# A change to a kernel

A Trainium2 kernel in raw Bass. Each change is traced through the code before it is run; then its result is given, and at the end why.

## The inputs

From the reference program:

~~~python
D_MODEL = 1024
BATCH = 1
SEQ = 512
DEPTH = 1
GRID_W = 64
CTX_LEN = 256
N_MIXERS = 2
N_CONV_LAYERS = (DEPTH + N_MIXERS - 1) // N_MIXERS
N_DELTA_LAYERS = DEPTH // N_MIXERS
CONV_WIDTH = 31
DN_HEADS = 8
DN_HEAD_DIM = D_MODEL // DN_HEADS
DN_SHORT_CONV = 5
DN_CHUNK = 64
N_DIRS = 2
DN_QKV = 3 * D_MODEL
DN_IN = 4 * D_MODEL + 2 * N_DIRS * DN_HEADS
FFN_HIDDEN = 4 * D_MODEL
EPS = 1e-6
DEPTH_2 = 2
N_DIFF_HEADS = 6
DIFF_HEAD_DIM = 64
DIFF_V_DIM = 2 * DIFF_HEAD_DIM
N_FOURIER_GROUPS = 4
FOURIER_GROUP_DIM = 64
ATTN_QK_W = N_DIFF_HEADS * 2 * DIFF_HEAD_DIM
ATTN_V_W = N_DIFF_HEADS * DIFF_V_DIM
FOURIER_W = N_FOURIER_GROUPS * FOURIER_GROUP_DIM
EVEN_IN_W = 2 * ATTN_QK_W + ATTN_V_W + FOURIER_W
EVEN_MIX_W = ATTN_V_W + FOURIER_W
CONV_K = 3
N_EXPERTS = 16
EC_CAPACITY_FACTOR = 2
D_EXPERT = 1024
ROPE_BASE = 10000.0
Q_BLOCK = 128
N_EVEN = (DEPTH_2 + 1) // 2
N_ODD = DEPTH_2 // 2
_drawn_inputs = setup_inputs
def setup_inputs(seed=0):
    out = dict(first_inputs(seed))
    for name, value in second_inputs(seed + 1).items():
        if name != "x":
            out[name + "_2"] = value
    return out
def setup_inputs(seed=0):
    import zlib
    import numpy as np
    out = dict(_drawn_inputs(seed))
    spreads = {}
    factors = {'norm1_g': 8.0,
     'norm2_g': 4.751,
     'conv_b_pw1': 8.0,
     'conv_b_dw': 6.403,
     'conv_ln_g': 8.0,
     'conv_ln_b': 8.0,
     'conv_b_pw2': 6.919,
     'norm_mix_2': 4.344,
     'norm_ffn_2': 5.709,
     'attn_q_norm_2': 8.0,
     'attn_k_norm_2': 8.0,
     'lam_q2_2': 3.125,
     'lam_k2_2': 2.686,
     'attn_subln_2': 8.0}
    for name, (base, spread) in spreads.items():
        noise = np.random.default_rng([zlib.crc32(name.encode()), seed]).standard_normal(out[name].shape)
        drawn = base * np.exp(spread * noise) if base else spread * noise
        out[name] = __import__('jax').numpy.asarray(drawn.astype(out[name].dtype))
    for name, factor in factors.items():
        out[name] = (out[name] * factor).astype(out[name].dtype)
    return out
~~~

## The kernel

This version passes the check below. Parts that the changes do not touch are left out, as marked.

~~~python
from contextlib import ExitStack
import numpy as np
import concourse.bass as bass
from concourse import mybir
F32 = mybir.dt.float32
ALU = mybir.AluOpType
ACT = mybir.ActivationFunctionType
AX = mybir.AxisListType
P = 128
D = 1024
DT = D // P
N = 512
NT = N // P
# ... lines 14 to 16 left out
SEGS = 8
SEG = 64
TAPS = 31
# ... lines 20 to 25 left out
HD = 64
# ... lines 27 to 30 left out
H = N // 2
# ... lines 32 to 39 left out
MOD_SUMS = {3: (3, 1), 4: (3, 2), 5: (4, 1), 6: (5, 1), 7: (6, 1), 8: (7, 1), 9: (8, 1)}
# ... lines 41 to 51 left out
COL = {}
# ... lines 53 to 60 left out
    COL[_n] = _at
    _at += _w
VEC_ROWS = [128, 123, 48 + 2 * TAPS, 128, 128, TAPS]
KCOL = {}
# ... lines 65 to 69 left out
KW = _at
K_FIRST = KCOL["upto"][0]
# ... lines 72 to 85 left out
    row, col = np.arange(N) // 64, np.arange(N) % 64
# ... lines 87 to 101 left out
def block_kernel(nc, A, out):
    def blk(w, r0, c0):
        return w[r0:r0 + D, c0:c0 + N].rearrange("(k p) n -> p k n", p=P)
    mods = [A["w_mod"][0], A["ada_w_2"][0], A["ada_w_2"][1]]
# ... lines 106 to 112 left out
    def add(src, release, slot=None):
        n = len(stream)
        stream.append((src, n % RING if slot is None else slot))
        owner_release.append(release)
        return n
    def add_mod(rnd):
        a, part = divmod(rnd, 3)
        return [add(mods[a][256 * b:256 * b + 256, 2048 * part:2048 * part + 2048].rearrange("(k p) n -> p k n", p=P),
# ... lines 121 to 127 stand in the diff
        if j == 0:
            T_TAPS = tiles(["dve"])
        if j % 2:
            T_CV[j - 1] = tiles(["act"])
    T_CV[DT - 1] = tiles(["act"])
    pw1_rows = A["conv_w_pw1"][0].rearrange("(k p) n -> p k n", p=P)
# ... lines 134 to 139 stand in the diff
    B_PW2 = [add(blk(A["conv_w_pw2"][0], 0, b * N), ("tile_done", T_PW2 + 4 * b + 4)) for b in range(2)]
# ... lines 141 to 145 left out
    for kind, i in MLP_LOADS:
# ... lines 147 to 153 left out
                release = ("tile_done", T_W2[half] + 4 * nh + 3) if kq else ("w2_half", 2 * half + nh + 1)
            B_W[i] = add(src, release, 2 + i % 2)
        else:
            rnd, q = 3 + i // 4, i % 4
            B_MOD.setdefault(rnd, []).append(add(blk(mods[rnd // 3], 0, (rnd % 3) * 2048 + q * N), ("mod_part", i + 1),
                                                 4 + i % 2))
    T_C = tiles(["act"] * 4)
# ... lines 161 to 180 left out
    FIRST = len(stream)
# ... lines 182 to 184 left out
    T_H, T_AFF, T_POS, T_LG = {}, {}, {}, {}
# ... lines 186 to 192 left out
    for part, half in UNITS:
# ... lines 194 to 201 left out
    SECOND = len(stream)
# ... lines 203 to 223 left out
    with ExitStack() as ctx:
        def sb(name, shape, dt=F32):
            return ctx.enter_context(nc.sbuf_tensor(name, shape, dt))
        S = {}
# ... lines 228 to 230 left out
        psum = ctx.enter_context(nc.psum_tensor("psum", [P, 8, 512], F32))
        STAT, MISC = 6, 7
        SCATTER = (6, 7, 4)
        ring = sb("ring", [P, RING * BLK])
        xT = sb("xT", [P, DT, N])
        hT = sb("hT", [P, DT, N])
        arena = sb("arena", [P, 12288])
        K = sb("K", [P, KW])
        vecT = sb("vecT", [P, 5 * P + TAPS])
        cpad = sb("cpad", [P, DT, 32])
        mod_rows = sb("mod_rows", [P, N])
        mod_raw = sb("mod_raw", [P, 9, 2, 16])
        modv = sb("modv", [P, 4, 48])
        gain = sb("gain", [P, 8, DT])
        gain1 = sb("gain1", [P, DT])
        sq = sb("sq", [P, 2, N])
        rms = sb("rms", [P, N])
        rstd = sb("rstd", [P, N])
# ... lines 249 to 254 stand in the diff
        gqk = sb("gqk", [P, 3])
        g_row = sb("g_row", [P, 2, HD])
        qk_ms = sb("qk_ms", [P, 15, 8])
# ... lines 258 to 269 left out
        ident, upto = const("ident"), const("upto")
# ... lines 271 to 282 left out
        def carve(base, at, *shape):
            n = int(np.prod(shape))
            v = base[:, at:at + n]
            if len(shape) == 2:
                v = v.rearrange("p (a b) -> p a b", a=shape[0])
            if len(shape) == 3:
                v = v.rearrange("p (a b c) -> p a b c", a=shape[0], b=shape[1])
            return v
# ... lines 291 to 298 left out
        x_tok = hT[:, :, :].rearrange("p a b -> p (a b)").rearrange("p (t d) -> p t d", t=NT)
# ... lines 300 to 315 left out
        x_ms, x_rms, x_inv = (carve(ntok, 16 + 8 * m, 2, NT) for m in range(3))
# ... lines 317 to 368 left out
        out_tok = carve(arena, 0, NT, D)
        def quarters(half):
            return half.rearrange("s (k p) -> s p k", k=4)
# ... lines 372 to 378 stand in the diff
            "sq_ready", "sq_used", "rms_ready", "scaled", "h_ready",
# ... lines 380 to 393 left out
        FREE = {"act": S["act_free"], "dve": S["dve_free"]}
        def emptied(t0):
            return lambda j: (FREE[tile_free[t0 + j][0]], tile_free[t0 + j][1])
# ... lines 397 to 435 left out
        def arrived(eng, n):
# ... lines 437 to 444 stand in the diff
        HALF_ORDER = [(j, half) for js, half in ((0, 0), (0, 1), (4, 1), (4, 0)) for j in range(js, js + 4)]
        SUMMED = {NORM2: DT - 1, FFN0: DT - 1, MIX1: 5, FFN1: 4}
        ROUTED = (FFN0, FFN1)
        ROUTE_GAIN = (4, 6)
        ROUTE_MOD = (1, 3)
# ... lines 450 to 453 left out
        def _(sp):
# ... lines 455 to 507 left out
                sp.wait_ge(S["tile_done"], (T_U[len(UNITS) - 1] if layer else T_WO + 4) + 4)
# ... lines 509 to 548 left out
            def load_small():
                for m, name in enumerate(("lam_q1_2", "lam_k1_2", "lam_q2_2", "lam_k2_2")):
                    sp.dma_start(lam_in[:, m, :], A[name][0].partition_broadcast(P)).then_inc(S["small_in"], 16)
                for m, name in enumerate(("attn_q_norm_2", "attn_k_norm_2")):
                    sp.dma_start(g_row[:, m, :], A[name][0].partition_broadcast(P)).then_inc(S["small_in"], 16)
                for layer in range(2):
# ... lines 555 to 561 stand in the diff
                    sp.dma_start(K[:, K_FIRST:K_LAST], A["const_k"][:, K_FIRST:K_LAST]).then_inc(S["const_rest"], 16)
                    load_taps()
                if n == 12:
                    load_small()
                if n == B_IN[1]:
                    sp.wait_ge(S["mlp_part"], 22 + 12 + 5 + 3)
                    sp.dma_start(ctx_tok[:, :, :], A["ctx_2"][0].rearrange("(t p) d -> p t d", p=P))\
                        .then_inc(S["ctx_in"], 16)
# ... lines 570 to 583 left out
        def _(pool):
            link_n = [0]
            def link(ins):
                link_n[0] += 1
                ins.then_inc(S["pool_link"], 1)
                pool.wait_ge(S["pool_link"], link_n[0])
            pool.memset(cpad[:, :, :], 0.0).then_inc(S["pads_zero"], 1)
            pool.memset(eps[:, :], EPS).then_inc(S["pads_zero"], 1)
            pool.memset(one[:, :], 1.0).then_inc(S["pads_zero"], 1)
            pool.memset(eps_v[:, :], EPS * P).then_inc(S["pads_zero"], 1)
            pool.memset(arena[:, 0:2 * UREP], 0.0).then_inc(S["pads_zero"], 1)
# ... lines 595 to 600 stand in the diff
                    ins = pool.tensor_tensor(modv[:, v, 16 * r:16 * r + 16], mod_raw[:, rnd, m, :], bias, ALU.add)
                    if v == slots[-1]:
                        ins.then_inc(S["mod_ready"], 1)
                    else:
                        link(ins)
                pool.wait_ge(S["mod_ready"], rnd + 1)
            def sum_squares(n, heads=False):
                for j in range(1, SUMMED[n]):
                    g = DT * n + j - (DT - SUMMED[MIX1] if n > MIX1 else 0)
                    pool.wait_ge(S["sq_ready"], g + 1)
                    if j == 1:
                        pool.wait_ge(S["scaled"], DT * SCALES[n])
# ... lines 613 to 615 left out
                            pool.wait_ge(S["o_ready"], HEADS)
                        pool.tensor_tensor(rms[:, :], sq[:, 0, :], sq[:, 1, :], ALU.add).then_inc(S["sq_used"], 2)
# ... lines 618 to 624 stand in the diff
                link(pool.tensor_scalar(gain1[:, :], modv[:, v, part:part + 8], 1.0, None, ALU.add))
                made.append(len(made) + 1)
# ... lines 627 to 633 stand in the diff
            pool.tensor_tensor(feature_w[:, :, 1], final_g, final_g, ALU.mult).then_inc(S["feature_w"], 1)
            pool.wait_ge(S["feature_w"], 2)
# ... lines 636 to 638 left out
            pool.wait_ge(S["const_rest"], 16)
            for m, j in enumerate(PE_CONV):
                if m >= 2:
# ... lines 642 to 648 stand in the diff
            mod_bias(2)
            made.append(len(made) + 1)
            pool.tensor_tensor(gain[:, 7, :], modv[:, 0, 16:24], vecT[:, COL["b_pw2"]:COL["b_pw2"] + 8], ALU.mult)\
                .then_inc(S["gains"], 1)
# ... lines 653 to 660 left out
                    pool.tensor_tensor(gain[:, 2, :], gain[:, 2, :], final_g, ALU.mult).then_inc(S["gains"], 1)
# ... lines 662 to 693 left out
            for m in range(2):
                pool.tensor_tensor(rope_cos[m], wave_cos, g_row[:, m, :].unsqueeze(1).to_broadcast([P, NT, HD]), ALU.mult)\
                    .then_inc(S["rope_tab"], 1)
                own, sin, g = (x.rearrange("p t (a b c) -> p t a b c", a=2, b=2) for x in
# ... lines 698 to 701 left out
            for layer in range(2):
                sum_squares(ROUTED[layer], layer == 0)
                if layer == 0:
# ... lines 705 to 710 stand in the diff
                rows(act, vec_rows[at:at + w, 0, :], A[name][0].rearrange("(r p) -> r p", p=P))
            for name, at in (("c_ctx_2", 16), ("final_g", 40)):
                rows(act, vec_rows[at:at + 8, 0, :], A[name].rearrange("(r p) -> r p", p=P))
# ... lines 714 to 723 left out
            def link(ins):
                link_n[0] += 1
                ins.then_inc(S["act_link"], 1)
                act.wait_ge(S["act_link"], link_n[0])
            def squares(n, src, ready, width=N, js=range(DT), order=None):
                for j in js:
                    g = DT * n + (j if order is None else order) - (DT - SUMMED[MIX1] if n > MIX1 else 0)
                    act.wait_ge(*ready(j))
                    if g >= 2:
                        act.wait_ge(S["sq_used"], g - 1)
# ... lines 734 to 741 stand in the diff
                for j in range(SUMMED[MIX1], DT):
                    act.wait_ge(*ready(j))
                    act.activation(late_sq[j - SUMMED[MIX1]], xT[:, j, :], ACT.Square).then_inc(S["late_sq"], 1)
            def token_root(n):
                if n == NORM2:
                    act.wait_ge(S["sq_used"], DT * NORM2 + DT)
                else:
                    act.wait_ge(S["n_ms"], 1)
                act.activation(n_tok[:, 0, :], psum[:, STAT, 0:NT], ACT.Sqrt, bias=eps[:, 0:1])\
                    .then_inc(S["rms_ready"], 1)
# ... lines 752 to 756 left out
            def shift(n, dst, bias, func=ACT.Identity):
                for j in range(DT):
                    act.wait_ge(S["scaled"], DT * SCALES[n] + j + 1)
                    act.activation(dst[:, j, :], dst[:, j, :], func, bias=bias[:, j:j + 1]).then_inc(S["h_ready"], 1)
            def mod_row(s):
                act.wait_ge(S["mod_row"], s + 1)
                act.activation(mod_rows[:, :], psum[:, MISC, :], ACT.Copy, scale=1.0 if s < 3 else float(P))\
                    .then_inc(S["mod_row_sb"], 1)
            def mod_turned(s):
                act.wait_ge(S["mod_turned"], s + 1)
                rnd, cond = MOD_SUMS.get(s, (s, 1))
                view = psum[:, MISC, :].rearrange("p (j q c) -> p q j c", j=4, q=4)
                act.activation(mod_raw[:, rnd, cond - 1, :].rearrange("p (q j) -> p q j", q=4), view[:, :, :, 0], ACT.Copy)\
# ... lines 770 to 784 stand in the diff
                    act.wait_ge(S["tile_done"], t + 1)
                    if j - 2 in PE_CONV:
                        act.wait_ge(S["u_ready"], PE_CONV.index(j - 2) + 1)
# ... lines 788 to 795 stand in the diff
                for r in (2, 3):
# ... lines 797 to 800 left out
            def conv_out(j):
                t = T_CV[j]
                act.wait_ge(S["tile_done"], t + 1)
                act.activation(cv[:, j, :], psum[:, t % 6, :], ACT.Identity,
                               bias=vecT[:, COL["b_dw"] + j:COL["b_dw"] + j + 1]).then_inc(FREE["act"], 1)
            for m in range(4):
# ... lines 807 to 812 stand in the diff
            mod_row(1)
# ... lines 814 to 817 left out
            act.activation(tmp[:, 0, :], psum[:, STAT, :], ACT.Copy).then_inc(S["mean_sb"], 1)
# ... lines 819 to 824 left out
            for j in range(DT):
                t = T_PW2 + j
                act.wait_ge(S["tile_done"], t + 1)
                if j >= 2:
                    act.wait_ge(S["x_pw2"], j - 1)
                act.activation(tmp[:, j % 2, :], psum[:, t % 6, :], ACT.Identity, bias=gain[:, 7, j:j + 1],
                               scale=modv[:, 0, 16 + j:17 + j]).then_inc(FREE["act"], 1)
# ... lines 832 to 865 left out
                    act.wait_ge(S["tile_done"], t + 2)
# ... lines 867 to 897 left out
            act.wait_ge(S["tile_done"], T_W1[1] + 16)
# ... lines 899 to 921 left out
                act.wait_ge(S["tile_done"], T_C + m + 1)
# ... lines 923 to 936 left out
                act.wait_ge(S["tile_done"], t + 1)
# ... lines 938 to 993 left out
                act.wait_ge(S["tile_done"], T_IC[3] + t + 1)
# ... lines 995 to 998 left out
            act.wait_ge(S["tile_done"], T_IU[3] + 2)
# ... lines 1000 to 1005 left out
                        act.wait_ge(S["tile_done"], T_F1 + 3)
# ... lines 1007 to 1009 left out
                    act.wait_ge(S["tile_done"], t + 1)
# ... lines 1011 to 1077 left out
                    act.wait_ge(S["tile_done"], t + 1)
# ... lines 1079 to 1137 left out
                    act.wait_ge(S["tile_done"], t + 2)
# ... lines 1139 to 1151 left out
        def _(pe):
# ... lines 1153 to 1157 left out
            def dense(t, w, col, src, kts, width=N, start=True, stop=True, ready=None):
                bank = psum[:, t % 6, :]
                for k in range(kts):
                    if ready is not None:
                        pe.wait_ge(*(ready(k) if callable(ready) else (S[ready[0]], ready[1] + k + 1)))
                    ins = pe.matmul(bank[:, 0:width], w[:, k, col:col + P], src(k), start=start and k == 0,
                                    stop=stop and k == kts - 1)
                return ins
# ... lines 1166 to 1172 left out
                ins.then_inc(S["tile_done"], 1)
            def norm_stat(n, width=N, js=range(DT)):
                for j in js:
                    if n and j == 0:
                        pe.wait_ge(S["rms_ready"], n)
                    g = DT * n + j
                    pe.wait_ge(S["sq_ready"], g + 1)
                    ins = pe.matmul(psum[:, STAT, 0:width], const("ones_d"), sq[:, g % 2, 0:width], start=j == 0,
                                    stop=j == DT - 1)
                    ins.then_inc(S["sq_used"], 1)
# ... lines 1183 to 1252 left out
                    ins.then_inc(S["tile_done"], 1)
            def x_stat(src, tile, tts, w, last=False):
                for m, tt in enumerate(tts):
# ... lines 1256 to 1259 left out
                    else:
                        ins = pe.matmul(at, src[:, P * m:P * m + P], feature_w[:, tile, :], start=False, stop=last,
                                        skip_group_check=True)
                return ins
            def x_widen(which):
                bank = (MISC, STAT)[which]
# ... lines 1266 to 1269 left out
            def router_shift(layer):
                pe.wait_ge(S["mod_ready"], 9)
                pe.wait_ge(S["small_in"], 16 * 8)
                for k in range(DT):
                    col = modv[:, ROUTE_MOD[layer], 24 + k:25 + k].to_broadcast([P, P])
# ... lines 1275 to 1280 left out
                for q in range(4):
                    for k in range(4):
                        ins = pe.matmul(psum[32 * q:32 * q + 32, MISC, 2 * E + 8 * k:2 * E + 8 * k + 8],
                                        ident.rearrange("p (m k) -> p k m", k=4)[:, k, :], affine[:, :, :, q],
# ... lines 1285 to 1294 stand in the diff
                    for q in range(4):
                        ins = pe.matmul(psum[32 * q:32 * q + 32, MISC, :], cpad[:, k, :], w[:, k % 2, q * N:(q + 1) * N],
                                        start=k == 0, stop=k == DT - 1, skip_group_check=True)
                ins.then_inc(S["mod_row"], 1)
            def mod_sum(s):
                rnd, cond = MOD_SUMS[s]
                pe.wait_ge(S["mod_raw_ready"], s)
                pe.wait_ge(S["mod_part"], 4 * (rnd - 2))
# ... lines 1303 to 1305 left out
                ins.then_inc(S["mod_row"], 1)
            def mod_turn(rnd):
                pe.wait_ge(S["mod_row_sb"], rnd + 1)
                for j in range(4):
                    ins = pe.transpose(psum[:, MISC, j * P:(j + 1) * P], mod_rows[:, j * P:(j + 1) * P], ident)
                ins.then_inc(S["mod_turned"], 1)
            for name in ("up_done", "down_half", "down_done", "gselT_done"):
# ... lines 1313 to 1332 stand in the diff
                bank = begin(t).rearrange("p (s w) -> p s w", s=SEGS)
# ... lines 1334 to 1336 left out
                for g in range(ROUNDS):
                    for c in range(SHIFTS):
                        ins = pe.matmul(bank[32 * c:32 * c + 32, :, :], taps[m % 2][:, g, c, :],
                                        u[:, c, :, SHIFTS * g:SHIFTS * g + SEG], start=g == 0, stop=g == ROUNDS - 1,
                                        skip_group_check=True)
                ins.then_inc(S["tile_done"], 1)
            def conv_mean(j):
# ... lines 1344 to 1347 left out
                return pe.matmul(psum[:, STAT, :], const("ones_d"), cv[:, j, :], start=j == 0, stop=j == DT - 1)
# ... lines 1349 to 1362 stand in the diff
                if m:
# ... lines 1364 to 1372 left out
            for j in range(DT):
# ... lines 1374 to 1378 left out
                dense(t, w, (j % 4) * P, lambda k: hT[:, k, :], DT,
                      ready=("h_ready", 8) if j == 0 else None).then_inc(S["tile_done"], 1)
# ... lines 1381 to 1413 left out
                product(t, s2, t2[0], True).then_inc(S["tile_done"], 1)
# ... lines 1415 to 1422 left out
                product(t + 1, w_quarter(slot, 1, 0), hT[:, 4:8, 0:H]).then_inc(S["tile_done"], 1)
# ... lines 1424 to 1427 left out
                product(t + 2, w_quarter(slot, 1, 1), t4[0]).then_inc(S["tile_done"], 1)
                after(at + 5)
                pe.wait_ge(S["mlp_read"], 2 * unit + 2)
                product(t + 3, s4, hT[:, 4:8, H:N]).then_inc(S["tile_done"], 1)
# ... lines 1432 to 1457 left out
                        ins.then_inc(S["tile_done"], 1)
# ... lines 1459 to 1471 left out
                        ins.then_inc(S["tile_done"], 1)
# ... lines 1473 to 1477 left out
                    product(t + 2, w_quarter(slots[kq], 1, 1), t4[kq]).then_inc(S["tile_done" if kq else "w2_half"], 1)
# ... lines 1479 to 1481 left out
                    product(t + 3, sums[kq][2], hid_quarter(kq, 1, 1)).then_inc(S["tile_done" if kq else "mlp_part"], 1)
# ... lines 1483 to 1499 left out
            ins.then_inc(S["x_ms"], 1)
            pe.wait_ge(S["ctx_scaled"], CT)
            for m in range(4):
                bank = begin(T_C + m)
                for i in range(2):
                    for t in range(CT):
                        ins = pe.transpose(bank[:, NC * i + P * t:NC * i + P * t + P],
# ... lines 1507 to 1513 stand in the diff
                pe.wait_ge(S["qk_roped"], roped)
                if n >= 2:
                    pe.wait_ge(S["qk_done"], n - 1)
                elif n == 0:
                    pe.wait_ge(S["scaled"], DT * SCALES[MIX0] + DT)
# ... lines 1519 to 1528 left out
            def in_context(b):
                w, t = arrived(pe, B_IN[b]), T_IC[b]
                for m in range(CT):
                    own = hcT[:, :, P * m:P * m + P]
# ... lines 1533 to 1539 left out
                        by_tokens(t + m, own, w).then_inc(S["tile_done"], 1)
                if b == 1:
                    ins.then_inc(S["tile_done"], 1)
# ... lines 1543 to 1560 left out
                in_product(t, in_h[1], s2, True).then_inc(S["tile_done"], 1)
# ... lines 1562 to 1567 left out
                in_product(t + 1, hT[:, 4:8, 0:H], w_quarter(slot, 1, 0)).then_inc(S["tile_done"], 1)
# ... lines 1569 to 1571 left out
                in_product(t + 2, in_h[3], w_quarter(slot, 1, 1)).then_inc(S["tile_done"], 1)
# ... lines 1573 to 1575 left out
                in_product(t + 3, hT[:, 4:8, H:N], s4).then_inc(S["tile_done"], 1)
# ... lines 1577 to 1584 left out
                ins.then_inc(S["tile_done"], 1)
# ... lines 1586 to 1589 left out
                ins.then_inc(S["tile_done"], 1)
# ... lines 1591 to 1597 left out
                ins.then_inc(S["tile_done"], 1)
# ... lines 1599 to 1601 left out
                by_tokens(T_Q + tt, hT[:, :, tt * P:(tt + 1) * P], w).then_inc(S["tile_done"], 1)
# ... lines 1603 to 1618 left out
                ins.then_inc(S["tile_done"], 1)
# ... lines 1620 to 1633 left out
                ins.then_inc(S["tile_done"], 1)
# ... lines 1635 to 1687 left out
                    ins.then_inc(S["tile_done"], 1)
# ... lines 1689 to 1754 left out
                ins.then_inc(S["tile_done"], 1)
# ... lines 1756 to 1921 left out
                product(t, wsum[(3 * u + 1) % 4], h2, True).then_inc(S["tile_done"], 1)
# ... lines 1923 to 1935 left out
                product(t + 1, w_quarter(slot, 1, 0), src[:, 4:8, 0:H]).then_inc(S["tile_done"], 1)
# ... lines 1937 to 1941 left out
                product(t + 2, w_quarter(slot, 1, 1), h4).then_inc(S["tile_done"], 1)
# ... lines 1943 to 1951 left out
                product(t + 3, wsum[(3 * u + 2) % 4], src[:, 4:8, H:N]).then_inc(S["tile_done"], 1)
# ... lines 1953 to 1966 left out
        def _(dve):
            link_n = [0]
            def link(ins):
                link_n[0] += 1
# ... lines 1971 to 1978 stand in the diff
                    dve.wait_ge(S["gains"], made)
                for j in range(DT):
                    ins = dve.scalar_tensor_tensor(out=dst[:, j, :], in0=src[:, j, :], scalar=gains[:, j:j + 1],
                                                   in1=rstd[:, 0:width], op0=ALU.mult, op1=ALU.mult)
                    ins.then_inc(S["scaled"], 1)
            def token_inverse(n):
                dve.wait_ge(S["rms_ready"], n + 1)
                dve.reciprocal(n_tok[:, 1, :], n_tok[:, 0, :]).then_inc(S["n_inv"], 1)
# ... lines 1987 to 2011 left out
            def vec(name, off=0):
                return vecT[:, COL[name] + off:COL[name] + off + 8]
            def add_to_x(t, g, j):
                dve.wait_ge(S["tile_done"], t + 1)
                dve.scalar_tensor_tensor(out=xT[:, j, :], in0=psum[:, t % 6, :], scalar=g[:, j:j + 1],
                                         in1=xT[:, j, :], op0=ALU.mult, op1=ALU.add).then_inc(FREE["dve"], 1)
            dve.memset(vec_rows[96:128, 4, 96:128], 0.0).then_inc(S["tap_pad"], 1)
            for name in ("a_ready", "y_dve", "acc_added"):
                dve.sem_inc(S[name], 1)
# ... lines 2021 to 2032 stand in the diff
                dve.wait_ge(*emptied(T_PW1[j])(1))
                if m >= 2:
                    dve.wait_ge(S["tile_done"], T_CV[PE_CONV[m - 2]] + 1)
# ... lines 2036 to 2062 left out
            dve.wait_ge(S["tile_done"], T_TAPS + 1)
            for g in range(2, 6):
                w = VEC_ROWS[g]
                ins = dve.tensor_copy(vecT[:, g * P:g * P + w], psum[:, T_TAPS % 6, (g - 2) * P:(g - 2) * P + w])
                if g < 5:
                    link(ins)
            ins.then_inc(FREE["dve"], 1)
# ... lines 2070 to 2075 stand in the diff
                else:
                    own_conv(j)
# ... lines 2078 to 2082 left out
            for j in range(DT):
                dve.wait_ge(FREE["act"], tile_free[T_PW2 + j][1])
                dve.tensor_tensor(xT[:, j, :], xT[:, j, :], tmp[:, j % 2, :], ALU.add).then_inc(S["x_pw2"], 1)
# ... lines 2086 to 2094 left out
            for m in range(2):
                dve.tensor_tensor_reduce(out=lam_pr[:, :], in0=lam_in[:, 2 * m, :], in1=lam_in[:, 2 * m + 1, :],
                                         scale=1.0, scalar=0.0, op0=ALU.mult, op1=ALU.add,
# ... lines 2098 to 2167 left out
                dve.wait_ge(S["tile_done"], t + 1)
# ... lines 2169 to 2187 left out
                dve.wait_ge(S["tile_done"], t + 3)
                dve.tensor_tensor(hid[:, 4 * v + 2:4 * v + 4, 0:H], um, bank_pair(t + 2), ALU.add).then_inc(FREE["dve"], 1)
                mod_steps(7 if unit == 0 else 2)
                dve.wait_ge(S["tile_done"], t + 4)
# ... lines 2192 to 2212 left out
                dve.wait_ge(S["tile_done"], t + 1)
# ... lines 2214 to 2229 left out
                dve.wait_ge(S["tile_done"], t + 2)
# ... lines 2231 to 2233 left out
                dve.wait_ge(S["tile_done"], t + 3)
# ... lines 2235 to 2252 left out
                dve.wait_ge(S["tile_done"], t + 4)
                gated_to_x(bank_pair(t + 3), 4 * nh, H, (None, FREE["dve"]))
            for half in range(2):
                for v in range(4):
                    w1_outputs(half, v)
# ... lines 2258 to 2272 stand in the diff
            dve.wait_ge(S["lam_exp"], 1)
            link(dve.tensor_tensor(lam[:, 4:5], lam[:, 3:4], lam[:, 2:3], ALU.subtract))
# ... lines 2275 to 2286 left out
                dve.wait_ge(S["tile_done"], T_IU[b])
# ... lines 2288 to 2341 left out
                dve.wait_ge(S["tile_done"], t + 1)
# ... lines 2343 to 2351 left out
                dve.wait_ge(S["tile_done"], t + 3)
# ... lines 2353 to 2358 left out
                dve.wait_ge(S["tile_done"], t + 4)
# ... lines 2360 to 2386 left out
            for kind, i, t in in_tiles:
                if kind == "f":
                    dve.wait_ge(S["tile_done"], t + 1)
# ... lines 2390 to 2392 left out
                    dve.tensor_tensor(f_odd[:, i, :], fT[:, i, 1:H], late, ALU.subtract).then_inc(S["f_folded"], 1)
# ... lines 2394 to 2400 stand in the diff
            dve.wait_ge(S["x_scaled"], DT)
            dve.wait_ge(S["tile_done"], T_F1 + 1)
            dve.tensor_copy(dft_cos, psum[:, T_F1 % 6, :].rearrange("p (a b) -> p a b", a=2)).then_inc(FREE["dve"], 1)
            dve.wait_ge(S["tile_done"], T_F1 + 2)
            dve.tensor_copy(dft_mid, psum[0:1, (T_F1 + 1) % 6, 0:H]).then_inc(FREE["dve"], 1)
            def token_waves_out(ft):
                dve.wait_ge(S["tile_done"], T_F2 + ft + 1)
# ... lines 2408 to 2483 left out
                dve.wait_ge(S["tile_done"], T_LG[layer] + 1)
# ... lines 2485 to 2495 left out
                dve.wait_ge(S["tile_done"], t + 1)
# ... lines 2497 to 2518 left out
                dve.wait_ge(S["tile_done"], t + 1)
# ... lines 2520 to 2627 left out
                dve.wait_ge(S["tile_done"], t + 1)
# ... lines 2629 to 2645 left out
                    dve.wait_ge(S["tile_done"], t + 2)
                    fold(z11, bank_pair(t + 1)).then_inc(FREE["dve"], 1)
                dve.wait_ge(S["tile_done"], t + 3)
# ... lines 2649 to 2652 left out
                dve.wait_ge(S["tile_done"], t + 4)
# ... lines 2654 to 2690 left out
                dve.wait_ge(S["tile_done"], t + 1)
# ... lines 2692 to 2703 left out
                dve.wait_ge(S["tile_done"], t + 2)
                out_to_x(bank_pair(t + 1), 4 * b, 0, FREE["dve"])
                dve.wait_ge(S["x_out"], 2 * b + 1)
                dve.wait_ge(S["tile_done"], t + 3)
# ... lines 2708 to 2710 left out
                dve.wait_ge(S["tile_done"], t + 4)
# ... lines 2712 to 2720 left out
                dve.wait_ge(S["tile_done"], t + 1)
# ... lines 2722 to 2731 left out
    const_k, dft_n = constants()
# ... lines 2733 to 2742 left out
~~~

## The check

Each version is built for the chip and then run in the instruction-level simulator with its race detector on. The run must end, and the outputs must be finite and agree with the reference within bounds. A version can fail by a data race, a semaphore race, a deadlock, NaN or inf, wrong values, a read of memory that it has not written, or a refusal by the build. The simulator fills memory that was never written with NaN and refuses most reads of bytes that still belong to an earlier tile.

## Change 1, to the kernel above

~~~diff
--- before.py
+++ after.py
@@ -121,7 +121,9 @@
                     ("mod_row", rnd + 1)) for b in range(4)]
     T_X = tiles(["dve"] * 8)
     T_V = tiles(["dve"])
-    B_MOD = {0: add_mod(0)}
+    B_MOD = {}
+    B_SCALE = [add(mods[0][512 * b:512 * b + 512, D:2 * D].rearrange("(k p) n -> p k n", p=P), ("row_raw", 1))
+               for b in range(2)]
     T_PW1, T_CV, B_PW1 = {}, {}, {}
     for j in range(DT):
         T_PW1[j] = tiles(["act"] * 2)
@@ -134,6 +136,9 @@
     for b in range(4):
         B_PW1[b] = add([pw1_rows[:, :, 256 * b + D * (1 - m):256 * b + D * (1 - m) + 256] for m in range(2)],
                        ("tile_done", T_PW1[2 * b + 1] + 2))
+        if b == 0:
+            B_MOD[0] = [add(mods[0][512 * m:512 * m + 512, 0:D].rearrange("(k p) n -> p k n", p=P), ("mod_row", 1))
+                        for m in range(2)]
     B_MOD[1] = add_mod(1)
     B_MOD[2] = add_mod(2)
     T_PW2 = tiles(["act"] * 8)
@@ -249,6 +254,8 @@
         tmp = sb("tmp", [P, 2, N])
         eps = sb("eps", [P, 1])
         n_tok = sb("n_tok", [P, 2, NT])
+        c_own = sb("c_own", [P, DT])
+        pw1_bias = sb("pw1_bias", [P, 4])
         ntok = sb("ntok", [P, 48])
         one = sb("one", [P, 1])
         eps_v = sb("eps_v", [P, 1])
@@ -372,7 +379,7 @@
         landed = [sem(f"landed{i}") for i in range(RING)]
         down_landed = sem("down_landed")
         for name in (
-            "vec_in", "taps_in", "x_in", "ctx_in", "const_in", "const_rest", "small_in", "stored",
+            "vec_in", "taps_in", "x_in", "c_own", "row_raw", "row_sb", "row_turned", "pw1_bias", "ctx_in", "const_in", "const_rest", "small_in", "stored",
             "tile_done", "act_free", "dve_free", "act_link", "dve_link", "pool_link", "pads_zero",
             "tap_pad", "taps_ready", "c_silu", "mod_part", "w2_half", "mod_row",
             "mod_row_sb", "mod_turned", "mod_raw_ready", "mod_ready",
@@ -437,8 +444,8 @@
             slot, value = landed_at[n]
             eng.wait_ge(landed[slot], value)
             return slot_like(slot, stream[n][0])
-        NORM1, LN, NORM2, FFN0, MIX1, FFN1 = range(6)
-        MIX0 = "mix0"
+        LN, NORM2, FFN0, MIX1, FFN1 = range(5)
+        NORM1, MIX0 = "norm1", "mix0"
         BIASED = {NORM1: 0, LN: 1, MIX0: 2}
         SCALES = {NORM1: 0, LN: 1, NORM2: 2, MIX0: 2, FFN0: 3, MIX1: 3, FFN1: 3}
         IN_HALVES = {NORM2: 0, MIX1: 1}
@@ -555,7 +562,6 @@
                     sp.dma_start(rw[:, layer, :, :], A["router_w_2"][layer].rearrange("(k p) e -> p k e", p=P))\
                         .then_inc(S["small_in"], 16)
             sp.dma_start(x_tok[:, :, :], A["x"][0].rearrange("(t p) d -> p t d", p=P)).then_inc(S["x_in"], 16)
-            sp.dma_start(K[:, 0:K_FIRST], A["const_k"][:, 0:K_FIRST]).then_inc(S["const_in"], 16)
             for n in range(FIRST):
                 load(n)
                 if n == 4:
@@ -595,6 +601,11 @@
             def mod_bias(rnd):
                 a, r = divmod(rnd, 3)
                 pool.wait_ge(S["mod_raw_ready"], rnd + 1 if rnd < 3 else rnd + 2)
+                if rnd == 0:
+                    link(pool.tensor_tensor(modv[:, 0, 0:8], mod_raw[:, 0, 0, 0:8], mod_raw[:, 0, 0, 8:16], ALU.add))
+                    pool.tensor_tensor(modv[:, 0, 0:8], modv[:, 0, 0:8], vecT[:, COL["b_mod0"]:COL["b_mod0"] + 8], ALU.add)\
+                        .then_inc(S["mod_ready"], 1)
+                    return
                 bias = vecT[:, COL[f"b_mod{a}"] + 16 * r:COL[f"b_mod{a}"] + 16 * r + 16]
                 slots = [1, 2] if rnd == 3 else [(0, 1, 3)[a]]
                 for m, v in enumerate(slots):
@@ -618,7 +629,7 @@
                     else:
                         pool.tensor_tensor(rms[:, :], rms[:, :], sq[:, g % 2, :], ALU.add).then_inc(S["sq_used"], 1)
                     pool.wait_ge(S["sq_used"], g + 1)
-            made = []
+            made = [1]
             def make_gain(n, v, part, g):
                 if made:
                     pool.wait_ge(S["gains"], made[-1])
@@ -627,7 +638,6 @@
                 pool.tensor_tensor(gain[:, n, :], gain1[:, :], vecT[:, COL[g[0]] + g[1]:COL[g[0]] + g[1] + 8],
                                    ALU.mult).then_inc(S["gains"], 1)
             mod_bias(0)
-            make_gain(0, 0, 8, ("norm1_g", 0))
             final_g = vecT[:, COL["final_g"]:COL["final_g"] + 8]
             pool.wait_ge(S["const_in"], 16)
             pool.tensor_copy(feature_w[:, :, 0], const("ones_d")[:, 0:DT]).then_inc(S["feature_w"], 1)
@@ -642,7 +652,7 @@
                     pool.wait_ge(S["tile_done"], T_CV[PE_CONV[m - 2]] + 1)
                 elif m == 0:
                     pool.wait_ge(*emptied(T_TAPS)(0))
-                    pool.wait_ge(S["sq_used"], DT)
+                    pool.wait_ge(S["x_ms"], 1)
                 w = w_dw[:, :, SHIFTS * j:SHIFTS * j + SHIFTS].unsqueeze(3).to_broadcast([P, ROUNDS, SHIFTS, 32])
                 pool.tensor_tensor(taps[m % 2], stack, w, ALU.mult).then_inc(S["taps_ready"], 1)
             mod_bias(1)
@@ -705,6 +715,8 @@
                     sum_squares(MIX1, True)
         @block.scalar
         def _(act):
+            act.dma_start(K[:, 0:K_FIRST], A["const_k"][:, 0:K_FIRST]).then_inc(S["const_in"], 16)
+            act.dma_start(c_own[:, :], A["c"][0].rearrange("(k p) -> p k", p=P)).then_inc(S["x_in"], 16)
             for name, at in (("c", 0), ("c_2", 8), ("norm2_g", 32), ("norm1_g", 24), ("conv_b_pw1", 48),
                              ("conv_b_dw", 64), ("conv_ln_g", 72), ("conv_ln_b", 80), ("conv_b_pw2", 88)):
                 w = A[name].shape[1] // P
@@ -734,8 +746,7 @@
                     act.activation(sq[:, g % 2, 0:width], src[:, j, :], ACT.Square).then_inc(S["sq_ready"], 1)
             def root(n, width=N):
                 act.wait_ge(S["sq_used"], DT * n + DT)
-                if n:
-                    act.wait_ge(S["scaled"], DT * SCALES[n])
+                act.wait_ge(S["scaled"], DT * SCALES[n])
                 act.activation(rms[:, 0:width], psum[:, STAT, 0:width], ACT.Sqrt, bias=eps[:, 0:1])\
                     .then_inc(S["rms_ready"], 1)
             def late_squares(ready):
@@ -770,15 +781,23 @@
                     .then_inc(S["mod_raw_ready"], 1)
             act.sem_inc(S["y_act"], 1)
             act.wait_ge(S["pads_zero"], 5)
-            squares(NORM1, xT, emptied(T_X))
-            root(NORM1)
+            act.wait_ge(S["x_in"], 32)
+            act.activation(cpad[:, :, 0], c_own[:, :], ACT.Silu).then_inc(S["c_own"], 1)
+            for t in range(NT):
+                ins = act.activation(carve(arena, 6656 + D * t, D), x_tok[:, t, :], ACT.Square,
+                                     accum_out=n_tok[:, 0, t:t + 1])
+            ins.then_inc(S["x_ms"], 1)
+            act.wait_ge(S["x_ms"], 1)
+            act.activation(n_tok[:, 0, :], n_tok[:, 0, :], ACT.Sqrt, scale=1.0 / D, bias=eps[:, 0:1]).then_inc(S["x_rms"], 1)
+            act.wait_ge(S["row_raw"], 1)
+            act.activation(mod_rows[:, :], psum[:, MISC, :], ACT.Copy).then_inc(S["row_sb"], 1)
             act.wait_ge(*emptied(T_V)(0))
-            act.activation(cpad[:, :, 0:3], vecT[:, 0:24].rearrange("p (i k) -> p k i", i=3), ACT.Silu)\
+            act.activation(cpad[:, :, 1:3], vecT[:, 8:24].rearrange("p (i k) -> p k i", i=2), ACT.Silu)\
                 .then_inc(S["c_silu"], 1)
             mod_row(0)
             mod_turned(0)
-            act.wait_ge(S["mod_ready"], 1)
-            shift(NORM1, hT, modv[:, 0, 0:8])
+            act.wait_ge(S["row_raw"], 2)
+            act.activation(mod_rows[:, 0:H], psum[:, STAT, 0:H], ACT.Copy).then_inc(S["row_sb"], 1)
             def pw1(j):
                 for m, dst in enumerate((glu_s, glu_a)):
                     t = T_PW1[j] + m
@@ -788,8 +807,12 @@
                     elif j >= 2:
                         act.wait_ge(S["u_own"], DVE_CONV.index(j - 2) + 1)
                     col = COL["b_pw1"] + (8 if m == 0 else 0) + j
+                    bias = vecT[:, col:col + 1]
+                    if j < 2:
+                        act.wait_ge(S["pw1_bias"], 1)
+                        bias = pw1_bias[:, 2 * m + j:2 * m + j + 1]
                     act.activation(dst[:, j % 2, :], psum[:, t % 6, :], ACT.Sigmoid if m == 0 else ACT.Identity,
-                                   bias=vecT[:, col:col + 1]).then_inc(FREE["act"], 1)
+                                   bias=bias).then_inc(FREE["act"], 1)
             def spread(m):
                 u = urep[m % 2]
                 act.wait_ge(S["u_base"], m + 1)
@@ -807,6 +830,9 @@
                 pw1(2 * m)
                 spread(m)
                 pw1(2 * m + 1)
+                if m == 0:
+                    act.wait_ge(S["mod_ready"], 1)
+                    shift(NORM1, hT, modv[:, 0, 0:8])
                 conv_out(2 * m)
                 if m == 3:
                     spread(4)
@@ -1285,10 +1311,7 @@
                                         start=True, stop=True, skip_group_check=True)
                 ins.then_inc(S["router_shift"], 1)
             def mod_gemv(rnd):
-                if rnd == 0:
-                    pe.wait_ge(S["c_silu"], 1)
-                else:
-                    pe.wait_ge(S["mod_raw_ready"], rnd)
+                pe.wait_ge(S["mod_raw_ready"], rnd)
                 for k in range(DT):
                     if k % 2 == 0:
                         w = arrived(pe, B_MOD[rnd][k // 2])
@@ -1313,20 +1336,51 @@
                 pe.sem_inc(S[name], 1)
             pe.wait_ge(S["const_in"], 16)
             pe.wait_ge(S["x_in"], 16)
+            def half_gemv(bs):
+                for k in range(4 * bs[0], 4 * bs[-1] + 4):
+                    w = arrived(pe, (B_SCALE, B_MOD[0])[len(bs) - 1][k // 4])
+                    for h in range(2):
+                        q = 2 * (k % 2) + h
+                        ins = pe.matmul(psum[32 * q:32 * q + 32, MISC, :], cpad[:, k, :], w[:, k % 4, h * N:(h + 1) * N],
+                                        start=k < 2, stop=k >= DT - 2, skip_group_check=True)
+                return ins
+            def turn_rows(n, js):
+                pe.wait_ge(S["row_sb"], n)
+                bank = (MISC, STAT)[n - 1]
+                for j in js:
+                    ins = pe.transpose(psum[:, bank, j * P:(j + 1) * P], mod_rows[:, j * P:(j + 1) * P], ident)
+                ins.then_inc(S["row_turned"], 1)
+            def shift_bias():
+                pe.wait_ge(S["mod_ready"], 1)
+                pe.wait_ge(S["scaled"], DT)
+                w = arrived(pe, B_PW1[0])
+                for k in range(DT):
+                    for m in range(2):
+                        q = 2 * (k % 2) + m
+                        ins = pe.matmul(psum[32 * q:32 * q + 32, STAT, 0:H], modv[:, 0, k:k + 1].to_broadcast([P, 32]),
+                                        w[m][:, k, :], start=k < 2, stop=k >= DT - 2, skip_group_check=True)
+                ins.then_inc(S["row_raw"], 1)
             for j in range(DT):
                 turn_tile(T_X + j, [(x_tok[:, t, j * P:(j + 1) * P], P) for t in range(NT)])
-            norm_stat(NORM1)
+                if j == 5:
+                    pe.wait_ge(S["c_own"], 1)
+                    half_gemv((0,))
+            pe.wait_ge(S["x_inv"], 1)
+            for tt in range(NT):
+                ins = pe.matmul(psum[:, STAT, tt * P:(tt + 1) * P], n_tok[:, 1, tt:tt + 1].to_broadcast([P, P]), ident,
+                                start=True, stop=True, skip_group_check=True)
+            ins.then_inc(S["x_wide"], 1)
             pe.wait_ge(S["vec_in"], 16 * N_VEC)
             turn_tile(T_V, [(vec_rows[0:VEC_ROWS[g], g, :], VEC_ROWS[g]) for g in (0, 1)])
-            mod_gemv(0)
-            mod_turn(0)
-            def pw1(j):
+            half_gemv((1,)).then_inc(S["row_raw"], 1)
+            turn_rows(1, range(4))
+            def pw1(j, ms=(0, 1)):
                 w = arrived(pe, B_PW1[j // 2])
-                for m in range(2):
+                for m in ms:
                     t = T_PW1[j] + m
                     begin(t)
-                    dense(t, w[m], (j % 2) * P, lambda k: hT[:, k, :], DT,
-                          ready=("h_ready", 0) if j == 0 and m == 0 else None).then_inc(S["tile_done"], 1)
+                    ready = ("scaled" if j == 0 else "h_ready", 0) if j in (0, 2) and m == 0 else None
+                    dense(t, w[m], (j % 2) * P, lambda k: hT[:, k, :], DT, ready=ready).then_inc(S["tile_done"], 1)
             def conv(j):
                 t, m = T_CV[j], PE_CONV.index(j)
                 u = urep[m % 2]
@@ -1349,14 +1403,23 @@
             for m in range(4):
                 pw1(2 * m)
                 if m == 0:
+                    pe.wait_ge(S["c_silu"], 1)
+                    pe.wait_ge(S["gains"], 1)
+                    half_gemv((0, 1)).then_inc(S["mod_row"], 1)
                     pe.wait_ge(S["taps_in"], 16 * N_TAPS)
                     pe.wait_ge(S["tap_pad"], 1)
                     turn_tile(T_TAPS, [(vec_rows[0:VEC_ROWS[g], g, :], VEC_ROWS[g]) for g in range(2, 6)])
+                    mod_turn(0)
+                    pw1(1, (0,))
+                    shift_bias()
+                    pw1(1, (1,))
+                    turn_rows(2, range(2))
                 if m == 2:
-                    pe.wait_ge(S["rms_ready"], 1)
+                    pe.wait_ge(S["pw1_bias"], 1)
                 if m >= 2:
                     conv_mean(2 * m - 3)
-                pw1(2 * m + 1)
+                if m:
+                    pw1(2 * m + 1)
                 conv(2 * m)
                 if m == 3:
                     mod_gemv(1)
@@ -1507,7 +1570,7 @@
                                            ctx_tok[:, t, (2 * m + i) * P:(2 * m + i + 1) * P], ident)
                 ins.then_inc(S["tile_done"], 1)
                 if m == 1:
-                    pe.wait_ge(S["x_inv"], 1)
+                    pe.wait_ge(S["x_inv"], 2)
                     x_widen(0)
             def turn_head(n):
                 roped, parts, dst, g = TURNS[n]
@@ -1971,8 +2034,7 @@
                 ins.then_inc(S["dve_link"], 1)
                 dve.wait_ge(S["dve_link"], link_n[0])
             def scale(n, src, dst, gains, width=N, made=0):
-                if n:
-                    dve.wait_ge(S["scaled"], DT * SCALES[n])
+                dve.wait_ge(S["scaled"], DT * SCALES[n])
                 dve.wait_ge(S["rms_ready"], n + 1)
                 link(dve.reciprocal(rstd[:, 0:width], rms[:, 0:width]))
                 if made:
@@ -2021,12 +2083,25 @@
             for j in range(DT):
                 dve.wait_ge(S["tile_done"], T_X + j + 1)
                 dve.tensor_copy(xT[:, j, :], psum[:, (T_X + j) % 6, :]).then_inc(FREE["dve"], 1)
+            dve.wait_ge(S["x_rms"], 1)
+            dve.reciprocal(n_tok[:, 1, :], n_tok[:, 0, :]).then_inc(S["x_inv"], 1)
             dve.wait_ge(S["tile_done"], T_V + 1)
             dve.tensor_copy(vecT[:, 0:P + VEC_ROWS[1]], psum[:, T_V % 6, 0:P + VEC_ROWS[1]]).then_inc(FREE["dve"], 1)
             dve.wait_ge(*emptied(T_V)(0))
             dve.tensor_copy(gqk[:, 1:2], vecT[:, COL["k_g"]:COL["k_g"] + 1])
             link(dve.tensor_scalar(gqk[:, 2:3], vecT[:, COL["subln"]:COL["subln"] + 1], 1.0 - LAM_INIT, None, ALU.mult))
-            scale(NORM1, xT, hT, gain[:, 0, :], made=1)
+            dve.wait_ge(S["row_turned"], 1)
+            part = psum[:, MISC, :].rearrange("p (j b h c) -> p b h j c", j=4, b=2, h=2)[:, :, :, :, 0]
+            scale_v = modv[:, 0, 8:16].rearrange("p (h j) -> p h j", h=2)
+            link(dve.tensor_tensor(scale_v, part[:, 0], vec("b_mod0", 8).rearrange("p (h j) -> p h j", h=2), ALU.add))
+            link(dve.tensor_tensor(scale_v, scale_v, part[:, 1], ALU.add))
+            dve.scalar_tensor_tensor(out=gain[:, 0, :], in0=modv[:, 0, 8:16], scalar=one[:, 0:1], in1=vec("norm1_g"),
+                                     op0=ALU.add, op1=ALU.mult).then_inc(S["gains"], 1)
+            dve.wait_ge(S["gains"], 1)
+            dve.wait_ge(S["x_wide"], 1)
+            for j in range(DT):
+                dve.scalar_tensor_tensor(out=hT[:, j, :], in0=xT[:, j, :], scalar=gain[:, 0, j:j + 1], in1=psum[:, STAT, :],
+                                         op0=ALU.mult, op1=ALU.mult).then_inc(S["scaled"], 1)
             def glu(j):
                 m = PE_CONV.index(j)
                 u = urep[m % 2]
@@ -2070,6 +2145,14 @@
             dve.wait_ge(*emptied(T_TAPS)(0))
             link(dve.memset(upad[:, :, 0:PAD], 0.0))
             link(dve.memset(upad[:, :, PAD + SEG:UPAD], 0.0))
+            dve.wait_ge(S["row_turned"], 2)
+            b_pw1 = vecT[:, COL["b_pw1"]:COL["b_pw1"] + 16].rearrange("p (m k) -> p m k", m=2)
+            part = psum[:, STAT, 0:H].rearrange("p (j b m c) -> p b m j c", j=2, b=2, m=2)[:, :, :, :, 0]
+            for m in range(2):
+                own = pw1_bias[:, 2 * m:2 * m + 2]
+                link(dve.tensor_tensor(own, part[:, 0, m], b_pw1[:, 1 - m, 0:2], ALU.add))
+                ins = dve.tensor_tensor(own, own, part[:, 1, m], ALU.add)
+            ins.then_inc(S["pw1_bias"], 1)
             for j in range(DT):
                 if j in PE_CONV:
                     glu(j)
@@ -2258,15 +2341,15 @@
                 for nh in range(2):
                     w2_outputs(half, nh)
             means = psum[:, STAT, 0:2 * NT].rearrange("p (t c) -> p c t", c=2)
-            dve.wait_ge(S["x_ms"], 1)
+            dve.wait_ge(S["x_ms"], 2)
             dve.tensor_scalar(x_ms[:, 1, :], means[:, 0, :], EPS, None, ALU.add).then_inc(S["x_ms_sb"], 1)
             dve.wait_ge(S["x_ms_sb"], 1)
             dve.scalar_tensor_tensor(out=x_ms[:, 0, :], in0=x_ms[:, 1, :], scalar=eps[:, 0:1], in1=means[:, 1, :],
                                      op0=ALU.mult, op1=ALU.add).then_inc(S["x_ms_sb"], 1)
-            dve.wait_ge(S["x_rms"], 1)
+            dve.wait_ge(S["x_rms"], 2)
             dve.reciprocal(x_inv, x_rms).then_inc(S["x_inv"], 1)
             dve.wait_ge(S["gains"], 9)
-            dve.wait_ge(S["x_wide"], 1)
+            dve.wait_ge(S["x_wide"], 2)
             for j in range(DT):
                 dve.scalar_tensor_tensor(out=hT[:, j, :], in0=xT[:, j, :], scalar=gain[:, 2, j:j + 1], in1=psum[:, MISC, :],
                                          op0=ALU.mult, op1=ALU.mult).then_inc(S["scaled"], 1)
@@ -2394,7 +2477,7 @@
                     dve.wait_ge(S["f_folded"], 3 * i + 2)
                     dve.tensor_tensor(fT[:, i, 1:H], fT[:, i, 1:H], late, ALU.add).then_inc(S["f_folded"], 1)
                     dve.nop().then_inc(FREE["dve"], 1)
-            dve.wait_ge(S["x_wide"], 2)
+            dve.wait_ge(S["x_wide"], 3)
             for j in range(DT):
                 dve.scalar_tensor_tensor(out=xT[:, j, :], in0=xT[:, j, :], scalar=vecT[:, COL["final_g"] + j:COL["final_g"] + j + 1],
                                          in1=psum[:, STAT, :], op0=ALU.mult, op1=ALU.mult).then_inc(S["x_scaled"], 1)
~~~

### Trace

1. The hunks, in order.
 - Loads: `B_SCALE` holds two 512x1024 blocks released by `row_raw` 1. `B_MOD[0]` becomes two blocks after `B_PW1[0]`, released by `mod_row` 1.
 - Buffers and semaphores: `c_own`, `pw1_bias`, `row_raw`, `row_sb`, `row_turned`. `x_ms`, `x_rms`, `x_inv` and `x_wide` gain an earlier use.
 - Norm indices: `LN` becomes 0 and `NORM1` a string.
 - SP: the `const_in` load leaves. ACT: it issues that load and a `c_own` load counting on `x_in`.
 - Pool: `mod_bias(0)` sums two halves, `made = [1]`, `make_gain(0)` goes, and the taps wait is on `x_ms`.
 - ACT: token squares, root, row copies, a late shift, and a corrected bias for pw1 0 and 1.
 - PE: `half_gemv`, `turn_rows`, `shift_bias`, and a reordered m == 0 trip.
 - DVE: inverse, gain from MISC, scaling from STAT, `pw1_bias`; later waits rise by one.

2. Blocks. 512 rows give four k of 1024 columns, 4096 words per partition, the same as `blk`'s 8 x 512. `half_gemv((0,))` runs k 0..3, `((1,))` k 4..7, both on `B_SCALE`; `((0, 1))` runs k 0..7 on `B_MOD[0]`. The quadrant is q = 2*(k%2)+h. k = 0 starts quadrants 0 and 1, k = 1 starts 2 and 3, k = 6 and 7 stop them. The Trainium skill's PSUM page makes the start flag clear a bank per written quadrant, so the four groups do not clear one another.

3. Does the second gemv read `cpad` while ACT writes it? ACT writes column 0 before `c_own` 1, which PE waits for. It writes columns 1:3 only after `act.wait_ge(S["row_raw"], 1)`, raised by the last matmul of `half_gemv((1,))`. PE's third gemv waits `c_silu` 1. Those accesses are ordered.

4. MISC: gemv, ACT copy (`row_sb` 1), PE transposes (`row_turned` 1), DVE reads through `gains` 1, then PE waits `gains` 1 before writing MISC again. Column j*128 + b*64 + h*32 matches `"p (j b h c)"`, and `vec("b_mod0", 8)` matches columns D:2D. For the shift, `mod_raw` entries 0:8 are parity 0 and 8:16 parity 1, so `mod_bias(0)` adds the right pair; its link orders the two adds.

5. STAT: four widening matmuls raise `x_wide` 1, DVE scales eight tiles, `shift_bias` waits `scaled` 8, ACT copies after `row_raw` 2, PE transposes after `row_sb` 2, DVE finishes at `pw1_bias` 1. `conv_mean(0)` starts at m == 1 behind ACT's evacuation of tile T_CV[0], which ACT reaches only after its own wait for `pw1_bias` 1. No overlap is visible. The bias index 2*m+j agrees with `b_pw1[:, 1 - m, 0:2]`, since block m = 0 comes from column offset D.

6. Can the late shift corrupt pw1 0 or 1? ACT shifts `hT` after its pw1(1), which waited for both tiles; PE's pw1(2) waits `h_ready` 1..8. `shift_bias` precedes the last product of `B_PW1[0]`, so the release T_PW1[1]+2 covers it.

7. Is there a cycle? ACT waits `row_raw` 2 before its first pw1. PE reaches `shift_bias` through tiles 9 and 10, T_TAPS = 11 and tile 12, reusing banks of tiles 3, 4, 5 and 6, all emptied by DVE. `mod_row` 1, `mod_row_sb` 1, `mod_turned` 1, `mod_raw_ready` 1 and `mod_ready` 1 follow without a pw1 evacuation. Tile 13 needs tile 7, also DVE's. ACT then waits `pw1_bias`, whose DVE producer needs T_TAPS and `row_turned` 2 only. No loop appears.

8. Indices. `root(LN)` waits `sq_used` 8 and `scaled` 8; `scale(LN)` waits `rms_ready` 1. Dropping one norm shifts both sides by 8 or 1. `gains` 1 now comes from DVE; Pool's next increment lies behind `mod_raw_ready`, which PE reached after `gains` 1, so the count stays ordered.

9. Scratch: squares cover arena words 6656 to 10752, inside 12288. Pool's taps wait changes to `x_ms` 1, the completion of the last square. DVE overwrites `x_tok`'s bytes in `hT` only after `x_inv`, behind `x_rms` and `x_ms`, and after all T_X tiles. Closed.

10. `x_in`. SP issues `sp.dma_start(x_tok[...]).then_inc(S["x_in"], 16)`. ACT now issues `act.dma_start(c_own[...]).then_inc(S["x_in"], 16)`. The total is 32. ACT's consumer waits for 32. PE keeps `pe.wait_ge(S["x_in"], 16)` and then transposes `x_tok[:, t, j * P:(j + 1) * P]`.

11. Does anything else hold PE until the token load lands? Its other wait here is `const_in` 16, raised by the constants load on ACT's queue, which says nothing about SP's load. The next, `c_own` 1, depends on ACT's 32 but stands after j == 5, so six tiles are transposed earlier. `turn_tile`'s own body is not printed, but bank emptying cannot cover a first load.

12. Can the small load meet the 16? `c_own` moves 4 KiB, `x_tok` 2 MiB. The Trainium skill's DMA page says two DMAs in flight on one semaphore can fill each other's count, that only the full increment means landed data, and that engines or queues give no completion order. So 16 may come from `c_own` alone or from a mixture. Before the change 16 meant precisely `x_tok`; now different increments can satisfy the wait.

13. Ranking. Steps 2 to 9 show no other fault. The wait at step 10 is ambiguous on every schedule and is met at PE's start. Its consequence, an unordered read of `x_tok` that may fetch unwritten NaN, comes just after the wait. The forecast is a semaphore race on `x_in`, with a data race on `x_tok` as the nearest alternative label.

Verdict before the run: it fails with a semaphore race (chance of passing: 4 in 100).

### Result

The version was refused by the build.

~~~text
ValueError: Your last dimension for in_c_dram ap.ap=[[1, 128], [128, 8]] isn't contiguous! This results in O(n) DMAs for 1 element each. Fix or silence with `dma_start(..., allow_slow_non_contiguous=True)` or `with nc.allow_non_contiguous_dma(reason=...)`, which add [1, 1] padding
  line 2823, in kernel: block_kernel(nc, aps, out)
  line 716, in block_kernel: @block.scalar
  line 719, in _: act.dma_start(c_own[:, :], A["c"][0].rearrange("(k p) -> p k", p=P)).then_inc(S["x_in"], 16)
~~~

## Trying a fix

The build refuses the `c_own` load: the source pattern [[1, 128], [128, 8]] steps 1 over 128 partitions and 128 over 8 entries, so its last dimension is not contiguous. `"(k p) -> p k"` in the new `act.dma_start(c_own...)` sets this off. `"(p k) -> p k"` gives 8 contiguous words per partition: column k holds element 8p+k, so `B_SCALE`, the only weights that meet this early column, must carry row 8p+k too. The third gemv and later rounds use (k p) weights, so the `c_silu` activation must rewrite column 0 from `vecT`, as before the change. The `x_in` count of steps 10 to 12 is a second fault: 16 can be reached without all of `x_tok`. Reusing the new names spares a semaphore: `c_own` counts only the load, and `row_sb` also counts the early Silu, its waits rising by one.

~~~diff
--- before.py
+++ after.py
@@ -123,5 +123,5 @@
     T_V = tiles(["dve"])
     B_MOD = {}
-    B_SCALE = [add(mods[0][512 * b:512 * b + 512, D:2 * D].rearrange("(k p) n -> p k n", p=P), ("row_raw", 1))
+    B_SCALE = [add(mods[0][:, D:2 * D].rearrange("(p k) n -> p k n", p=P)[:, 4 * b:4 * b + 4, :], ("row_raw", 1))
                for b in range(2)]
     T_PW1, T_CV, B_PW1 = {}, {}, {}
@@ -717,5 +717,5 @@
         def _(act):
             act.dma_start(K[:, 0:K_FIRST], A["const_k"][:, 0:K_FIRST]).then_inc(S["const_in"], 16)
-            act.dma_start(c_own[:, :], A["c"][0].rearrange("(k p) -> p k", p=P)).then_inc(S["x_in"], 16)
+            act.dma_start(c_own[:, :], A["c"][0].rearrange("(p k) -> p k", p=P)).then_inc(S["c_own"], 16)
             for name, at in (("c", 0), ("c_2", 8), ("norm2_g", 32), ("norm1_g", 24), ("conv_b_pw1", 48),
                              ("conv_b_dw", 64), ("conv_ln_g", 72), ("conv_ln_b", 80), ("conv_b_pw2", 88)):
@@ -782,6 +782,7 @@
             act.sem_inc(S["y_act"], 1)
             act.wait_ge(S["pads_zero"], 5)
-            act.wait_ge(S["x_in"], 32)
-            act.activation(cpad[:, :, 0], c_own[:, :], ACT.Silu).then_inc(S["c_own"], 1)
+            act.wait_ge(S["c_own"], 16)
+            act.activation(cpad[:, :, 0], c_own[:, :], ACT.Silu).then_inc(S["row_sb"], 1)
+            act.wait_ge(S["x_in"], 16)
             for t in range(NT):
                 ins = act.activation(carve(arena, 6656 + D * t, D), x_tok[:, t, :], ACT.Square,
@@ -793,5 +794,5 @@
             act.activation(mod_rows[:, :], psum[:, MISC, :], ACT.Copy).then_inc(S["row_sb"], 1)
             act.wait_ge(*emptied(T_V)(0))
-            act.activation(cpad[:, :, 1:3], vecT[:, 8:24].rearrange("p (i k) -> p k i", i=2), ACT.Silu)\
+            act.activation(cpad[:, :, 0:3], vecT[:, 0:24].rearrange("p (i k) -> p k i", i=3), ACT.Silu)\
                 .then_inc(S["c_silu"], 1)
             mod_row(0)
@@ -1346,5 +1347,5 @@
                 return ins
             def turn_rows(n, js):
-                pe.wait_ge(S["row_sb"], n)
+                pe.wait_ge(S["row_sb"], n + 1)
                 bank = (MISC, STAT)[n - 1]
                 for j in js:
@@ -1364,5 +1365,5 @@
                 turn_tile(T_X + j, [(x_tok[:, t, j * P:(j + 1) * P], P) for t in range(NT)])
                 if j == 5:
-                    pe.wait_ge(S["c_own"], 1)
+                    pe.wait_ge(S["row_sb"], 1)
                     half_gemv((0,))
             pe.wait_ge(S["x_inv"], 1)
~~~

Both early operands now pair element 8p+k, and each partition reads one contiguous run. `row_sb` reaches 1 at the early Silu, 2 after `row_raw` 1 and 3 after `row_raw` 2; PE passes each wait before the next increment can come. `x_in` 16 again means `x_tok` alone, and no semaphore is added. Rewriting column 0 is ordered by `row_raw` and `c_silu`. A fault that the refusal hid, in left-out counts or scratch overlaps, is the main risk. Chance of passing: 70 in 100.

The patched version passed the check.

The run confirms the whole patch, which was not run on a chip. It cures the refused load and adds no semaphore; the weight layout and the separate `x_in` count were not tested alone. "must rewrite column 0" is too strong: `B_MOD[0]` and `add_mod` could take the (p k) split instead. "each partition reads one contiguous run" holds for `c_own` only: a `B_SCALE` block takes columns D:2D of four wider rows, so each partition reads four runs of 1024 words, each contiguous in its last dimension. The patch keeps the change's aim and gives up only its (k p) early layout; column 0 is computed twice.

## Why change 1 failed

In a raw Bass kernel like this one the builder refuses a DMA whose last dimension is not contiguous unless it is allowed explicitly. That rule comes from the message; the Trainium skill's DMA page gives the cost, one descriptor per element. Before the change, `c` came in through `vec_rows` with `"(r p) -> r p"`, contiguous in its last dimension, and PE turned it.

The trace's `x_in` finding is a separate ordering fault by the code's counts, which no run tested alone. Less than a load's full increment does not say that its data landed, so a count of 16 shared by two loads in flight that add up to 32 does not show which of them it counts. Before the change `x_tok` had the printed count to itself.

On a chip. The build refuses this version, so no program exists and nothing reaches a chip.

The trace in hindsight. What step 10 says is true, but it left out what decides: it quoted the new load as `act.dma_start(c_own[...]).then_inc(S["x_in"], 16)`, cutting out the source pattern, and looked only at the semaphore. No step worked out the pattern's strides, though `rearrange("(k p) -> p k", p=P)` on a flat vector is visible in the diff. The neighbouring ACT loads of vectors use `rearrange("(r p) -> r p", p=P)`, whose last step is 1, and they are turned on PE through `vec_rows`; that contrast pointed at the new form.

Step 13 is false in its forecast: it ranked the `x_in` wait first and named a semaphore race. A refusal while the instructions are being built comes before any simulated wait. Steps 2 to 9 had not checked the new DMA's operands. The count in steps 10 to 12, 16 + 16 = 32 against a wait for 16, holds as a reading of the code; the patched version removes it together with the refused pattern, so no run shows it alone.

To carry over. When a change adds a DMA, for example one that spreads a flat DRAM vector over partitions, write out its [step, count] pairs and check, before tracing semaphores, that the last step is 1 or that the code allows a non-contiguous last dimension explicitly. If the layout is then changed to `(p k)`, check that every weight block multiplied by that vector, while it has that layout, uses the same split.
